# Reordering of the first chunk's start-up: early weight units, first-unit split, context-row copies and folded-weight store

A Trainium2 kernel in raw Bass, reviewed for correctness before it was run.

## The reference

~~~python
import jax, jax.numpy as jnp
from jax import lax
import numpy as np
D_MODEL = 1024
BATCH = 1
SEQ = 2048
DEPTH = 1
D_MIX = D_MODEL
D_POOL = D_MIX // 2
D_SGU = D_MIX - D_POOL
POOL_WINDOWS = (2, 4, 8, 16)
N_POOL_GROUPS = len(POOL_WINDOWS)
POOL_GROUP = D_POOL // N_POOL_GROUPS
N_SGU_HEADS = 4
SGU_HEAD = D_SGU // N_SGU_HEADS
CHUNK = 128
SPLITS = (D_POOL, 2 * D_POOL, 2 * D_POOL + D_SGU, 2 * D_POOL + 2 * D_SGU)
D_IN_PROJ = 2 * D_POOL + 3 * D_SGU
DEEPNORM_ALPHA = (2.0 * DEPTH) ** 0.25
DEEPNORM_BETA = (8.0 * DEPTH) ** -0.25
LN_EPS = 1e-5
kernel_name = "hybrid_pool_sgu_deepnorm_adaln"
def _layer_norm(x):
    xf = x.astype(jnp.float32)
    mu = jnp.mean(xf, axis=-1, keepdims=True)
    var = jnp.mean(jnp.square(xf - mu), axis=-1, keepdims=True)
    return ((xf - mu) * lax.rsqrt(var + LN_EPS)).astype(x.dtype)
def _pool_mixer(xa, w_pool, pool_scale):
    B, S, _ = xa.shape
    xg = xa.reshape(B, S, N_POOL_GROUPS, POOL_GROUP)
    cs = jnp.cumsum(xg.astype(jnp.float32), axis=1)
    cs = jnp.pad(cs, ((0, 0), (1, 0), (0, 0), (0, 0)))
    t = jnp.arange(S)
    pooled = []
    for g, w in enumerate(POOL_WINDOWS):
        lo = jnp.maximum(t + 1 - w, 0)
        cs_g = cs[:, :, g, :]
        win_sum = cs_g[:, 1:] - cs_g[:, lo]
        count = (t + 1 - lo).astype(jnp.float32)
        pooled.append(win_sum / count[None, :, None])
    pooled = jnp.stack(pooled, axis=2).astype(xa.dtype) - xg
    y = jnp.einsum('bsgc,gcd->bsgd', pooled, w_pool)
    return y.reshape(B, S, D_POOL) * pool_scale
def _sgu_mixer(u, v, ln_g, ln_b, w_s, b_s):
    B, S, _ = u.shape
    n_chunks = S // CHUNK
    v = v.reshape(B, n_chunks, CHUNK, N_SGU_HEADS, SGU_HEAD)
    v = _layer_norm(v) * ln_g + ln_b
    causal = jnp.tril(jnp.ones((CHUNK, CHUNK), dtype=bool))
    w = jnp.where(causal[None], w_s, 0)
    mixed = jnp.einsum('hts,bnshd->bnthd', w, v) + jnp.transpose(b_s)[:, :, None]
    return u * mixed.reshape(B, S, D_SGU)
def _hybrid_layer(x, c, w_ada, b_ada, w_in, w_pool, pool_scale,
                  sgu_ln_g, sgu_ln_b, w_sgu, b_sgu, w_out, ln_g, ln_b):
    mod = jax.nn.silu(c) @ w_ada + b_ada
    shift, scale, gate = jnp.split(mod, 3, axis=-1)
    h = _layer_norm(x) * (1 + scale[:, None]) + shift[:, None]
    proj = h @ w_in
    xa, ga, u, v, gb = jnp.split(proj, SPLITS, axis=-1)
    ya = _pool_mixer(xa, w_pool, pool_scale) * jax.nn.silu(ga)
    yb = _sgu_mixer(jax.nn.gelu(u, approximate=False), jax.nn.gelu(v, approximate=False),
                    sgu_ln_g, sgu_ln_b, w_sgu, b_sgu) * jax.nn.silu(gb)
    y = jnp.concatenate([ya, yb], axis=-1) @ w_out
    z = DEEPNORM_ALPHA * x + gate[:, None] * y
    return _layer_norm(z) * ln_g + ln_b
def setup_inputs(seed: int = 0) -> dict:
    key = jax.random.key(seed)
    ks = jax.random.split(key, 16)
    f32 = jnp.float32
    x = jax.random.normal(ks[0], (BATCH, SEQ, D_MODEL), f32)
    c = jax.random.normal(ks[1], (BATCH, D_MODEL), f32)
    w_ada = jax.random.normal(ks[2], (DEPTH, D_MODEL, 3 * D_MODEL), f32) * (0.5 * D_MODEL ** -0.5)
    b_ada = jax.random.normal(ks[3], (DEPTH, 3 * D_MODEL), f32) * 0.02
    w_in = jax.random.normal(ks[4], (DEPTH, D_MODEL, D_IN_PROJ), f32) * D_MODEL ** -0.5
    w_pool = jax.random.normal(ks[5], (DEPTH, N_POOL_GROUPS, POOL_GROUP, POOL_GROUP), f32) * POOL_GROUP ** -0.5
    pool_scale = 1.0 + 0.1 * jax.random.normal(ks[6], (DEPTH, D_POOL), f32)
    sgu_ln_g = 1.0 + 0.1 * jax.random.normal(ks[7], (DEPTH, N_SGU_HEADS, SGU_HEAD), f32)
    sgu_ln_b = 0.02 * jax.random.normal(ks[8], (DEPTH, N_SGU_HEADS, SGU_HEAD), f32)
    w_sgu = jax.random.normal(ks[9], (DEPTH, N_SGU_HEADS, CHUNK, CHUNK), f32) * CHUNK ** -0.5
    b_sgu = 1.0 + 0.1 * jax.random.normal(ks[10], (DEPTH, N_SGU_HEADS, CHUNK), f32)
    w_out = jax.random.normal(ks[11], (DEPTH, D_MIX, D_MODEL), f32) * (D_MIX ** -0.5 * DEEPNORM_BETA)
    ln_g = 1.0 + 0.1 * jax.random.normal(ks[12], (DEPTH, D_MODEL), f32)
    ln_b = 0.02 * jax.random.normal(ks[13], (DEPTH, D_MODEL), f32)
    return {"x": x, "c": c, "w_ada": w_ada, "b_ada": b_ada, "w_in": w_in,
            "w_pool": w_pool, "pool_scale": pool_scale, "sgu_ln_g": sgu_ln_g,
            "sgu_ln_b": sgu_ln_b, "w_sgu": w_sgu, "b_sgu": b_sgu, "w_out": w_out,
            "ln_g": ln_g, "ln_b": ln_b}
def reference(x, c, w_ada, b_ada, w_in, w_pool, pool_scale, sgu_ln_g, sgu_ln_b,
              w_sgu, b_sgu, w_out, ln_g, ln_b):
    for l in range(DEPTH):
        x = _hybrid_layer(x, c, w_ada[l], b_ada[l], w_in[l], w_pool[l], pool_scale[l],
                          sgu_ln_g[l], sgu_ln_b[l], w_sgu[l], b_sgu[l], w_out[l],
                          ln_g[l], ln_b[l])
    return x
_drawn_inputs = setup_inputs
def setup_inputs(seed=0):
    import zlib
    import numpy as np
    out = dict(_drawn_inputs(seed))
    spreads = {}
    factors = {'b_ada': 8.0,
     'pool_scale': 8.0,
     'sgu_ln_g': 8.0,
     'sgu_ln_b': 64.0,
     'b_sgu': 8.0,
     'ln_b': 2.772}
    for name, (base, spread) in spreads.items():
        noise = np.random.default_rng([zlib.crc32(name.encode()), seed]).standard_normal(out[name].shape)
        drawn = base * np.exp(spread * noise) if base else spread * noise
        out[name] = __import__('jax').numpy.asarray(drawn.astype(out[name].dtype))
    for name, factor in factors.items():
        out[name] = (out[name] * factor).astype(out[name].dtype)
    return out
~~~

## The kernel before

This version passed the check below.

Parts that the change does not touch are left out, as marked.

~~~python
from contextlib import ExitStack
import concourse.bass as bass
from concourse import mybir
ALU = mybir.AluOpType
ACT = mybir.ActivationFunctionType
F32 = mybir.dt.float32
F32R = mybir.dt.float32r
P = 128
T = 512
TILES = T // P
G = 4
WINDOWS = (2, 4, 8, 16)
HALO = 16
EPS = 1e-5
V_UNITS = 4
IN_UNITS = V_UNITS + 4 * G
OUT_UNITS = 8
UNITS = IN_UNITS + OUT_UNITS
FAST = (1, 2)
PRODUCTS = 7
FAST_UNITS = IN_UNITS + 2 * PRODUCTS
PARTS = ((0, 0, 0, 0), (0, 1, 1, 0), (1, 2, 2, 0), (1, 3, 3, 0), (2, 4, 0, 0), (2, 5, 1, 0), (3, 6, 2, 1), (3, 7, 3, 1),
         (4, 4, 0, 1), (4, 5, 1, 1), (5, 6, 0, 1), (5, 7, 1, 1), (6, 4, 2, 1), (6, 4, 2, 0), (6, 5, 3, 1), (6, 5, 3, 0))
READ_IN = {IN_UNITS + 3 + 2 * i: i for i in range(PRODUCTS - 1)}
LATE_IN = {25: 0, 26: 1, 27: 2, 28: 3}
PREP_LOAD_IN = {(0, 18): 0, (0, 19): 1, (0, 27): 2, (1, 6): 3}
GATE_IN = {(0, 23): 0, (0, 26): 1, (1, 2): 2, (1, 8): 3}
SUMS_IN = {(0, 24): 0, (1, 0): 1, (1, 4): 2, (1, 9): 3}
PREP_STORE_IN = {(0, 25): 0, (1, 2): 1, (1, 6): 2, (1, 11): 3}
F_SLOTS = 2
S_SLOTS = 4
AHEAD = 2
MOD_COLS = 16
SGU_AFTER = (8, 10, 14, 17)
MIX_IN = (9, 11, 15, 19)
YS_IN = (10, 12, 16, 20)
FIRST_SGU_AFTER = (10, 11, 14, 17)
FIRST_MIX_IN = (11, 12, 15, 19)
FIRST_YS_IN = (11, 12, 16, 20)
EARLY = (0, 4, 5, 6, 1, 2, 3, 7)
EARLY_CHANNEL = (4, 5, 6)
EARLY_LANDING = {0: 2, 4: 0, 5: 1, 6: 3, 1: 2, 2: 0, 3: 1, 7: 3}
FIRST_LOOP = 8
XA_UNITS = tuple(V_UNITS + 4 * g for g in range(G))
FOLD_AFTER = {6: 1, 8: 2, 10: 3}
XA_ALONE = (12, 16)
GATE_BIAS_IN = 15
GATE_HIGH_IN = 16
LAST_SPLITS_IN = {18: (20,), 19: (21, 22), 20: (23, 24, 25, 26, 27)}
LAST_ORDER = ((0, 0, (0, 1, 2)), (1, 0, (0, 1, 2)), (0, 0, (3,)), (1, 0, (3,)), (0, 1, (0, 1, 2, 3)),
              (1, 1, (0, 1, 2, 3)), (2, 0, (0, 1, 2, 3)), (2, 1, (0, 1, 2, 3)), (3, 0, (0, 1, 2, 3)))
LAST_DONE = ((0, 0), (1, 0), (0, 1), (1, 1), (2, 0), (2, 1), (3, 0), (3, 1), (3, 2))
QUARTER = 256
LAST_GATED_FROM = 11
X_LOAD_IN = 6
X_STATS_IN = {10: 0, 11: 1, 12: 2, 13: 3}
X_ROWS_IN = 14
X_TURN_AFTER = 15
X_STORE_IN = 15
X_CENTRE_IN = {19: (0, 1), 20: (2, 3), 21: (4, 5), 22: (6, 7)}
H_IN = {20: (0, 1), 21: (2, 3), 22: (4, 5), 23: (6, 7)}
FAST_X_LOAD_IN = 2
FAST_X_STATS_IN = {5: 0, 6: 1, 7: 2, 8: 3}
FAST_X_ROWS_IN = 9
FAST_X_TURN_AFTER = 9
FAST_X_STORE_IN = 10
FAST_X_CENTRE_IN = {13: (0,), 14: (1, 2), 15: (3,), 16: (4,), 17: (5,), 18: (6,), 19: (7,)}
ROWS_BACK = 2
FAST_H_IN = {24: (0,), 26: (1,), 29: (2,), 30: (3,)}
NEXT_H_IN = {0: (4, 5), 1: (6, 7)}
M_SLOTS = 8
GATE_UNITS = 8
PE_MODS = (0, 1)
DVE_MODS = tuple(m for m in range(MOD_COLS) if m not in PE_MODS)
WARM_UP = 10
V_C, V_SHIFT, V_SCALE, V_PS, V_LG, V_LB, V_ROWS = 0, 8, 16, 24, 28, 32, 36
class Steps:
    def __init__(self, sem, per_chunk):
        self.sem, self.per_chunk, self.n = sem, per_chunk, per_chunk
    def begin(self, chunk):
        assert self.n == self.per_chunk
        self.chunk, self.n = chunk, 0
    def then(self, eng, instruction):
        self.n += 1
        instruction.then_inc(self.sem, 1)
        eng.wait_ge(self.sem, self.chunk * self.per_chunk + self.n)
def hybrid_layer(nc, x, x_channels, w_units, mod_units, vectors, b_gate, ln_g, ln_b, b_sgu, w_pool, w_sgu, out):
    D = x.shape[1]
    KT = D // P
    HALF = D // 2
    CHUNKS = x.shape[0] // T
    ALPHA = 2.0 ** 0.25
# ... lines 93 to 95 left out
    token_rows = nc.dram_tensor("token_rows", [2 * TILES, P], F32).ap()
    low_units = nc.dram_tensor("low_units", [IN_UNITS, P, D], F32).ap()
    out_units = nc.dram_tensor("out_units", [PRODUCTS, 2, P, D], F32).ap()
    xa_units = nc.dram_tensor("xa_units", [G, P, D], F32).ap()
    with ExitStack() as ctx:
        def sb(name, shape, dt=F32):
            return ctx.enter_context(nc.sbuf_tensor(name, shape, dt))
        def sem(name):
            return ctx.enter_context(nc.semaphore(name))
# ... lines 105 to 116 left out
        E = sb("sgu_bias", [P, G, P])
        ident, ones = sb("identity", [P, P]), sb("ones", [P, P])
        ones_high = yH[:, KT - 1, 0:P]
        X = sb("xa", [P, HALO + T])
        S = [sb("sum_a", [P, HALO + T]), sb("sum_b", [P, HALO + T])]
# ... lines 122 to 155 left out
        bgate_row = wS[0:1, :]
        rows_turned = vec_rows[0:2 * TILES, :]
        A = ctx.enter_context(nc.psum_tensor("bank_a", [P, 4, T], F32))
        B = ctx.enter_context(nc.psum_tensor("bank_b", [P, 4, T], F32))
        w_landed = [sem(f"w_landed{i}") for i in range(2 * F_SLOTS)]
        early_landed = w_landed[:F_SLOTS] + [sem("w_landed_gate_rows"), sem("w_landed_spare")]
        m_landed = [sem(f"m_landed{i}") for i in range(M_SLOTS)]
        xn_landed = [sem(f"xn_landed{j}") for j in range(TILES)]
        z_landed = [sem(f"z_landed{j}") for j in range(TILES)]
        z_stored = [sem(f"z_stored{j}") for j in range(TILES)]
        vec_landed, small_landed, rows_landed = sem("vec_landed"), sem("small_landed"), sem("rows_landed")
        wsgu_landed, bgate_landed = sem("wsgu_landed"), sem("b_gate_landed")
        const_ready, ident_zero, mask_ready = sem("const_ready"), sem("ident_zero"), sem("mask_ready")
        x_rstd, v_rstd, z_rstd = sem("x_rstd_ready"), sem("v_rstd_ready"), sem("z_rstd_ready")
        w_high, w_low = sem("w_high_ready"), sem("w_low_ready")
        unit_done = sem("unit_done")
        low_stored = [sem(f"w_low_stored{i}") for i in range(S_SLOTS)]
        v_low_stored, v0_low_stored = sem("v_w_low_stored"), sem("v0_w_low_stored")
        low_landed = [sem(f"w_low_landed{i}") for i in range(S_SLOTS)]
        vec_turned, vec_ready = sem("vec_turned"), sem("vec_ready")
        c_tanh, c_ready = sem("c_tanh_ready"), sem("c_ready")
        mod_multiplied, mod_used = sem("mod_unit_used_by_tensor"), sem("mod_unit_used_by_vector")
        gate_added = sem("gate_unit_added")
        mod_ready, c_row_summed, c_row_ready = sem("mod_ready"), sem("c_row_summed"), sem("c_row_ready")
        last_gated = sem("last_weights_gated")
        wt_high, wt_low = sem("wt_high_ready"), sem("wt_low_ready")
        e_done, e_ready = sem("e_done"), sem("e_ready")
        bias_halved = sem("sgu_bias_halved")
        folded, fold_copied = sem("xa_folded"), sem("xa_folded_copied")
        xa_landed = [sem(f"xa_landed{i}") for i in range(len(XA_ALONE))]
        xa_stored, pool_landed = sem("xa_stored"), sem("w_pool_landed")
# ... lines 187 to 243 left out
        def early_bank(k):
            return (0, 2, 2)[k] if k < 3 else 3
        def early_w(unit):
            if unit < V_UNITS:
                return tuple(t[:, 2 * unit:2 * unit + 2, :].rearrange("p a b -> p (a b)") for t in (yH, yL))
            return wH[:, unit % S_SLOTS, :], wL[:, unit % S_SLOTS, :]
        def early_float(unit):
            return (wF[:, 0, :], wF[:, 1, :], gateB[:, :], wS[:, :])[EARLY_LANDING[unit]]
        def landing(c, n):
# ... lines 253 to 264 left out
        def w_float(c, n):
# ... lines 266 to 270 left out
            return gv[:, 2 * (slot - F_SLOTS):2 * (slot - F_SLOTS) + 2, :].rearrange("p j t -> p (j t)")
        def xa_float(g):
            return w_float(0, XA_UNITS[g])
        def fold_banks(g):
# ... lines 275 to 315 left out
        def _(sp):
            def load_w(c, n):
# ... lines 318 to 325 left out
                if held and low_loaded(*held[-1]):
                    sp.wait_ge(w_high, base(held[-1][0]) + held[-1][1] + 1)
                elif held:
                    sp.wait_ge(w_low, lows(*held[-1]))
                else:
                    sp.wait_ge(w_low, len(EARLY))
                if first and n == XA_UNITS[1] + F_SLOTS:
                    sp.wait_ge(xa_stored, 32)
                if c in FAST and n >= IN_UNITS:
                    if c == FAST[0] and n == IN_UNITS:
# ... lines 336 to 341 left out
                sp.dma_start(w_float(c, n), source).then_inc(w_landed[slot], 16)
            def store_xa(g):
                sp.wait_ge(fold_copied, g + 1)
                sp.dma_start(xa_units[g], xa_float(g)).then_inc(xa_stored, 16)
            def store_low(n):
                sp.wait_ge(w_low, max(n + 1, len(EARLY)))
                stored = low_stored[n % S_SLOTS] if n >= V_UNITS else v_low_stored if n else v0_low_stored
                sp.dma_start(low_units[n], w_of(0, n)[1].bitcast(F32)).then_inc(stored, 16)
            def prep_load(q):
                if q == 0:
                    sp.wait_ge(w_low, XA_ALONE[-1] + 1)
                if q == 1:
                    sp.wait_ge(sgu_done, G)
# ... lines 355 to 368 left out
            def load_m(m):
                before = m - M_SLOTS
                if before in PE_MODS:
                    sp.wait_ge(mod_multiplied, PE_MODS.index(before) + 1)
                elif before >= 0:
                    sp.wait_ge(mod_used, DVE_MODS.index(before) + 1)
                sp.dma_start(m_slot(m), mod_units[m]).then_inc(m_landed[m_sem(m)], 16)
            def load_early(unit):
                i = EARLY_LANDING[unit]
                held = [u for u in EARLY[:EARLY.index(unit)] if EARLY_LANDING[u] == i]
                if held:
                    sp.wait_ge(w_low, EARLY.index(held[-1]) + 1)
                sp.dma_start(early_float(unit), w_units[unit]).then_inc(early_landed[i], 16)
            for j in range(TILES):
                if j == TILES - 1:
# ... lines 384 to 386 left out
            load_early(0)
            load_m(2)
            load_m(3)
            load_early(4)
            sp.dma_start(wpF[:, :].rearrange("p (g d) -> p g d", g=G),
                         w_pool.rearrange("g c d -> c g d")).then_inc(pool_landed, 16)
            load_m(4)
            load_m(5)
            load_early(5)
            load_early(6)
            load_m(6)
            load_m(7)
            load_early(1)
            for m in range(8, 12):
                load_m(m)
            store_xa(0)
            sp.wait_ge(xa_stored, 16)
            load_early(2)
            sp.dma_start(wt[:, :], w_sgu).then_inc(wsgu_landed, 16)
            sp.dma_start(bsguB[:, :], b_sgu.broadcast_to([P, G * P])).then_inc(small_landed, 16)
            for m in range(12, MOD_COLS):
                load_m(m)
            load_early(3)
            load_early(7)
            for m in range(MOD_COLS, MOD_COLS + GATE_UNITS):
                load_m(m)
            sp.wait_ge(w_low, len(EARLY))
            sp.dma_start(bgate_row, b_gate).then_inc(bgate_landed, 16)
            def chunk(c, first, last):
                _, x_rows_in, _, _ = x_tables(c)
                for n in range(V_UNITS if first else 0, units(c)):
# ... lines 418 to 431 left out
                    if first and n == UNITS - 1:
                        sp.wait_ge(xa_stored, G * 16)
                    if (c, n) in PREP_STORE_IN:
                        prep_store(PREP_STORE_IN[c, n])
# ... lines 436 to 489 left out
        def _(pool):
            nc.gpsimd.memset(ident[:, :], 0.0).then_inc(ident_zero, 1)
            nc.gpsimd.memset(ones[:, :], 1.0).then_inc(const_ready, 1)
            nc.gpsimd.memset(minus_half[:, :], -0.5).then_inc(const_ready, 1)
            nc.gpsimd.memset(halo[:, :, :], 0.0).then_inc(const_ready, 1)
# ... lines 495 to 532 left out
        def _(act):
            def early_high(unit):
                i = EARLY_LANDING[unit]
                nth = sum(1 for u in EARLY[:EARLY.index(unit) + 1] if EARLY_LANDING[u] == i)
                act.wait_ge(early_landed[i], nth * 16)
                nc.scalar.activation(early_w(unit)[0], early_float(unit), ACT.Copy).then_inc(w_high, 1)
            def split_high(c, n):
                c, n = own(c, n)
# ... lines 541 to 548 left out
                if c == 0 and n in XA_ALONE:
                    act.wait_ge(fold_copied, XA_UNITS.index(n) + 1)
                else:
                    act.wait_ge(w_landed[landing(c, n)], landed_at(c, n))
                nc.scalar.activation(w_of(c, n)[0], w_float(c, n), ACT.Copy).then_inc(w_high, 1)
            def h_evacuate(c, k):
                shift, scale = modc[:, k // 2, k % 2:k % 2 + 1], modc[:, k // 2, 2 + k % 2:3 + k % 2]
# ... lines 556 to 559 left out
                    bank = B[:, early_bank(k), :]
                    nc.scalar.activation(hH[:, k, :], bank, ACT.Identity, bias=shift, scale=scale).then_inc(h_high, 1)
                    nc.scalar.activation(hF[k % 2], bank, ACT.Identity, bias=shift, scale=scale).then_inc(h_full, 1)
                else:
                    act.wait_ge(xT_ready, (c - 1) * KT + k + 1)
                    act.wait_ge(unit_done, base(c - 1) + IN_UNITS)
                    act.wait_ge(h_low, c * KT + k - 1)
                    nc.scalar.activation(hF[k % 2], xT[:, k, :], ACT.Identity, bias=shift, scale=scale)
                    nc.scalar.activation(hH[:, k, :], xT[:, k, :], ACT.Identity, bias=shift, scale=scale)\
                        .then_inc(h_high, 1)
            nc.scalar.dma_start(vec_rows[:, :], vectors).then_inc(vec_landed, 16)
            act.wait_ge(vec_turned, 1)
            nc.scalar.activation(cols[:, :], B[:, 3, 0:V_ROWS], ACT.Copy).then_inc(vec_ready, 1)
            act.wait_ge(vec_ready, 1)
            nc.scalar.activation(ctanh[:, :], cols[:, V_C:V_C + KT], ACT.Tanh, scale=0.5).then_inc(c_tanh, 1)
            for half in range(2):
                act.wait_ge(c_row_summed, half + 1)
                nc.scalar.activation(c_row[:, half * T:(half + 1) * T], A[:, half, :], ACT.Copy).then_inc(c_row_ready, 1)
            for j in range(TILES - 1):
                act.wait_ge(x_offset, j + 1)
                nc.scalar.activation(xn[:, j, :], xn[:, j, :], ACT.Identity, bias=xoff[:, j:j + 1],
                                     scale=xrs[:, j:j + 1]).then_inc(x_ready, 1)
            def fold_copy(g):
                act.wait_ge(folded, g + 1)
                for half, bank in enumerate(fold_banks(g)):
                    done = nc.scalar.activation(xa_float(g)[:, half * T:(half + 1) * T], bank, ACT.Copy)
                done.then_inc(fold_copied, 1)
                act.wait_ge(fold_copied, g + 1)
            early_high(0)
            h_evacuate(0, 0)
            h_evacuate(0, 1)
            fold_copy(0)
            early_high(4)
            early_high(5)
            early_high(6)
            h_evacuate(0, 2)
            early_high(1)
            h_evacuate(0, 3)
            early_high(2)
            h_evacuate(0, 4)
            h_evacuate(0, 5)
            early_high(3)
            early_high(7)
            act.wait_ge(small_landed, 16)
            nc.scalar.activation(bsguB[:, :], bsguB[:, :], ACT.Copy, scale=0.5).then_inc(bias_halved, 1)
            h_evacuate(0, 6)
            h_evacuate(0, 7)
            act.wait_ge(mask_ready, 1)
            nc.scalar.activation(ones_rounded, ones[:, :], ACT.Copy)
            nc.scalar.activation(sgu_high_row, wt[:, :], ACT.Copy).then_inc(wt_high, 1)
            act.wait_ge(unit_done, V_UNITS)
            for j in range(TILES):
                nc.scalar.activation(gv[:, j, :], A[:, j, :], ACT.Gelu).then_inc(v_gelu, 1)
            act.wait_ge(unit_done, V_UNITS + 1)
            nc.scalar.activation(X[:, HALO:], B[:, 0, :], ACT.Copy).then_inc(xa_copied, 1)
            fold_copy(1)
            split_high(0, FIRST_LOOP)
# ... lines 617 to 621 left out
            act.wait_ge(yp_ready, 1)
            nc.scalar.activation(yH[:, 0, :], yP[:, :], ACT.Copy).then_inc(yp_high, 1)
            def chunk(c, first, last):
                sgu_after, mix_in, ys_in = places(first)
                _, _, _, h_in = x_tables(c)
                for n in range(FIRST_LOOP if first else 0, IN_UNITS + 1 if last else units(c)):
                    if not last and n == x_turn_after(c) + 1:
                        act.wait_ge(x_rows_turned, c + 1)
                        nc.scalar.activation(rows_turned, A[0:2 * TILES, 0, 0:P], ACT.Copy).then_inc(rows_copied, 1)
                    if not (last and n in LAST_SPLITS_IN):
                        split_high(c, n + AHEAD)
# ... lines 633 to 641 left out
                    if n > V_UNITS and g < G:
                        act.wait_ge(unit_done, base(c) + n)
                        if step == 0:
                            wait(act, pooled, c * G + g)
                            nc.scalar.activation(X[:, HALO:], B[:, 0, :], ACT.Copy).then_inc(xa_copied, 1)
                        if step == 1:
                            wait(act, gb_gated, c * G + g)
# ... lines 649 to 657 left out
                    for g in range(G):
                        if n == V_UNITS + 4 * g + 3:
                            act.wait_ge(yp_ready, c * G + g + 1)
                            nc.scalar.activation(yH[:, g, :], y_float(c, g), ACT.Copy).then_inc(yp_high, 1)
                        if n == ys_in[g] and c not in FAST:
                            act.wait_ge(ys_ready, c * G + g + 1)
                            nc.scalar.activation(yH[:, G + g, :], mixed[:, :], ACT.Copy).then_inc(ys_high, 1)
                        if n == ys_in[g] and c in FAST:
                            act.wait_ge(ys_ready, c * G + g + 1)
                            nc.scalar.activation(aH[:, g, :], mixed[:, 0:T // 2], ACT.Copy)
                            act.wait_ge(s12_ready, FAST.index(c) * G + g + 1)
                            nc.scalar.activation(yH[:, G + g, :], s12, ACT.Copy).then_inc(ys_high, 1)
                    if c in FAST and n in LATE_IN:
                        g = LATE_IN[n]
                        act.wait_ge(unit_done, base(c) + IN_UNITS + 4)
                        act.wait_ge(s34_ready, FAST.index(c) * G + g + 1)
                        nc.scalar.activation(yH[:, g, :], s34[:, g, :], ACT.Copy).then_inc(s34_high, 1)
                    if last and n in LAST_SPLITS_IN:
                        for unit in LAST_SPLITS_IN[n]:
                            if unit < IN_UNITS + 4:
                                split_high(c, unit)
                            else:
                                i = unit - IN_UNITS - 4
                                act.wait_ge(last_gated, i + 1)
                                nc.scalar.activation(lastH[:, i, :], xn[:, i, :], ACT.Copy).then_inc(last_high, 1)
                    if first and n == GATE_HIGH_IN:
                        act.wait_ge(gate_added, GATE_UNITS + 1)
                        nc.scalar.activation(ones_high, ones[:, :], ACT.Copy)
                        nc.scalar.activation(gate_high_row, gateB[:, :], ACT.Copy).then_inc(gate_high, 1)
                    if first and n == IN_UNITS - 1:
                        act.wait_ge(gate_summed, 2)
                        for half, bank in enumerate((A[:, 0, :], B[:, 0, :])):
                            nc.scalar.activation(gateB[:, half * HALF:(half + 1) * HALF], bank, ACT.Copy)\
                                .then_inc(gate_ready, 1)
                    if not last and n in h_in:
                        for k in h_in[n]:
                            h_evacuate(c + 1, k)
                    if c - 1 in FAST and n in NEXT_H_IN:
                        for k in NEXT_H_IN[n]:
                            h_evacuate(c, k)
            run_chunks(chunk)
        @block.vector
        def _(dve):
            vec = nc.vector
            def early_low(unit):
                dve.wait_ge(w_high, EARLY.index(unit) + 1)
                high, low = early_w(unit)
                vec.tensor_tensor(low, early_float(unit), high.bitcast(F32), ALU.subtract).then_inc(w_low, 1)
            def split_low(c, n):
                c, n = own(c, n)
                if low_loaded(c, n):
                    return
                dve.wait_ge(w_high, base(c) + n + 1)
                if c == 0:
                    dve.wait_ge(low_stored[n % S_SLOTS], min(n // S_SLOTS - 1, IN_UNITS // S_SLOTS - 1) * 16)
                high, low = w_of(c, n)
                vec.tensor_tensor(low, w_float(c, n), high.bitcast(F32), ALU.subtract).then_inc(w_low, 1)
            def h_split(c, k):
                dve.wait_ge(h_high, c * KT + k + 1)
                if c == 0:
                    dve.wait_ge(h_full, k + 1)
                vec.tensor_tensor(hL[:, k, :], hF[k % 2], hH[:, k, :].bitcast(F32), ALU.subtract).then_inc(h_low, 1)
            def aggregate(steps, out_stats, in_stats, last_stats):
                steps.then(dve, last_stats)
# ... lines 722 to 731 left out
            def x_normalise(c, k):
                dve.wait_ge(token_rows_landed, c * 32)
                dve.wait_ge(xT_landed[k // 2], c * 16)
                vec.tensor_tensor(xT[:, k, :], xT[:, k, :], meanB, ALU.subtract).then_inc(x_centred, 1)
                dve.wait_ge(x_centred, (c - 1) * KT + k + 1)
                vec.tensor_tensor(xT[:, k, :], xT[:, k, :], rstdB, ALU.mult).then_inc(xT_ready, 1)
            def mod_sum(m):
                m_wait(dve, m)
                if DVE_MODS.index(m) == 0:
                    dve.wait_ge(c_row_ready, 2)
                vec.scalar_tensor_tensor(out=m_slot(m), in0=m_slot(m), scalar=1.0, in1=c_row, op0=ALU.mult,
                                         op1=ALU.mult, accum_out=mod_at(m)).then_inc(mod_used, 1)
# ... lines 744 to 756 left out
            def mod_cols_of(k):
                for m in (2 * k, 2 * k + 1):
                    if m in PE_MODS:
                        dve.wait_ge(mod_multiplied, PE_MODS.index(m) + 1)
                    else:
                        dve.wait_ge(mod_used, DVE_MODS.index(m) + 1)
                for m in (2 * k, 2 * k + 1):
                    bias = cols[:, V_SHIFT + m % 2 * KT + k:V_SHIFT + m % 2 * KT + k + 1]
                    total = mod_total(m)[:, 0:1] if m in PE_MODS else mod_at(m)
                    done = vec.tensor_tensor(mod_at(m), total, bias, ALU.add)
                done.then_inc(mod_ready, 1)
            dve.wait_ge(x_rstd, TILES)
            vec.tensor_scalar(xn[:, TILES - 1, :], xn[:, TILES - 1, :], xmv[:, TILES - 1, 0:1],
                              xrs[:, TILES - 1:TILES], ALU.subtract, ALU.mult).then_inc(x_last, 1)
            mod_cols_of(0)
            early_low(0)
            mod_sum(2)
            h_split(0, 0)
            mod_sum(3)
            mod_cols_of(1)
            h_split(0, 1)
            early_low(4)
            mod_sum(4)
            mod_sum(5)
            mod_cols_of(2)
            early_low(5)
            early_low(6)
            h_split(0, 2)
            early_low(1)
            mod_sum(6)
            mod_sum(7)
            mod_cols_of(3)
            mod_sum(8)
            mod_sum(9)
            mod_cols_of(4)
            h_split(0, 3)
            early_low(2)
            mod_sum(10)
            mod_sum(11)
            mod_cols_of(5)
            h_split(0, 4)
# ... lines 798 to 828 left out
            dve.wait_ge(wt_high, 1)
            vec.tensor_tensor(sgu_low_row, wt[:, :], sgu_high_row.bitcast(F32), ALU.subtract).then_inc(wt_low, 1)
            def sgu_bias():
                dve.wait_ge(e_done, 1)
# ... lines 833 to 887 left out
            def mix(c, g):
                dve.wait_ge(ys_summed, c * G + g + 1)
                dve.wait_ge(u_gelu, c * G + g + 1)
                vec.tensor_tensor(mixed[:, :], mixed[:, :], ug[:, :], ALU.mult).then_inc(ys_mixed, 1)
            def y_low(c, g, high, low, row, src):
                dve.wait_ge(high, c * G + g + 1)
                if c == 0 and g == 0 and row == 0:
                    dve.wait_ge(v0_low_stored, 16)
                elif c == 0 and row > 1:
                    dve.wait_ge(v_low_stored, (V_UNITS - 1) * 16)
                if c in FAST and src is mixed:
                    vec.tensor_tensor(aL[:, g, :], mixed[:, 0:T // 2], aH[:, g, :].bitcast(F32), ALU.subtract)
                    src = s12
                vec.tensor_tensor(yL[:, row, :], src[:, :], yH[:, row, :].bitcast(F32), ALU.subtract).then_inc(low, 1)
            def late_low(c, g):
                dve.wait_ge(s34_high, FAST.index(c) * G + g + 1)
                vec.tensor_tensor(yL[:, g, :], s34[:, g, :], yH[:, g, :].bitcast(F32), ALU.subtract).then_inc(s34_low, 1)
            def gate_weights(q):
                dve.wait_ge(gate_ready, 2)
# ... lines 907 to 1007 left out
            def chunk(c, first, last):
# ... lines 1009 to 1022 left out
                for n in range(FIRST_LOOP if first else 0, IN_UNITS + 1 if last else units(c)):
# ... lines 1024 to 1080 left out
                    if last and n in LAST_SPLITS_IN:
                        for unit in LAST_SPLITS_IN[n]:
                            if unit < IN_UNITS + 4:
                                split_low(c, unit)
                            else:
                                i = unit - IN_UNITS - 4
                                dve.wait_ge(last_high, i + 1)
                                vec.tensor_tensor(lastL[:, i, :], xn[:, i, :], lastH[:, i, :].bitcast(F32),
                                                  ALU.subtract).then_inc(last_low, 1)
                    if n == V_UNITS + 1:
                        v_norm_of(c, 1)
# ... lines 1092 to 1167 left out
        def _(pe):
# ... lines 1169 to 1199 left out
                pe.wait_ge(vec_ready, 1)
                pe.wait_ge(c_ready, 1)
                m_wait(pe, m)
                for a in range(KT):
                    last = mm(mod_total(m), m_slot(m)[:, a * P:(a + 1) * P],
                              csilu[:, a:a + 1].broadcast_to([P, P]), start=(a == 0), stop=(a == KT - 1))
                last.then_inc(mod_multiplied, 1)
            def c_as_row():
                pe.wait_ge(c_ready, 1)
                for half in range(2):
                    for i in range(G):
                        k = half * G + i
                        last = mm(A[:, half, i * P:(i + 1) * P], csilu[:, k:k + 1].broadcast_to([P, P]), ident[:, :],
                                  start=True, stop=True)
                    last.then_inc(c_row_summed, 1)
            def warm(n):
                for _ in range(n):
                    mm(A[:, 2, 0:P], ident[:, :], ones[:, :], start=True, stop=True)
            def sgu_bias():
                pe.wait_ge(wt_low, 1)
                pe.wait_ge(v_gelu, TILES)
                mm(A[:, 3, :], ones_rounded, sgu_high_row, start=True, stop=False)
                mm(A[:, 3, :], ones_rounded, sgu_low_row, start=False, stop=True).then_inc(e_done, 1)
            def fold_xa(g):
                if g == 0:
                    pe.wait_ge(pool_landed, 16)
                    pe.wait_ge(w_landed[0], 16)
                    pe.wait_ge(h_full, 1)
                    pe.wait_ge(mod_ready, mod_column(1))
                elif g == 1:
                    pe.wait_ge(w_landed[0], landed_at(0, XA_UNITS[g]))
                    pe.wait_ge(v_gelu, 2)
                else:
# ... lines 1233 to 1241 left out
            def turn_x_rows(c):
# ... lines 1243 to 1245 left out
                nc.tensor.transpose(A[0:2 * TILES, 0, 0:P], xmv[:, :, :].rearrange("p j s -> p (j s)"),
                                    ident[:, :]).then_inc(x_rows_turned, 1)
            def sgu_product(c, h):
                pe.wait_ge(v_norm, (c + 1) * TILES)
                if c == 0 and h == 1:
                    pe.wait_ge(e_ready, 1)
                wait(pe, ys_summed, c * G + h - 1)
                cut = slice(h * P, (h + 1) * P)
                for j in range(TILES):
                    last = mm(A[:, 2 + h % 2, j * P:(j + 1) * P], gv[:, j, cut], wt[:, cut],
                              start=True, stop=True)
                last.then_inc(sgu_done, 1)
            def early_v(k, passes):
                q = k // 2
                return token_unit(early_w(q), q, (2 * q, 2 * q + 1), A, hH, hL, parts=(k % 2,), passes=passes)
            def early_channel(unit, ks):
                pe.wait_ge(w_low, EARLY.index(unit) + 1)
                pe.wait_ge(h_low, ks[-1] + 1)
                return channel_unit(early_w(unit), B[:, unit - V_UNITS, :], ks)
            def early_high_passes(k):
                pe.wait_ge(h_high, k + 1)
                pe.wait_ge(w_low, EARLY.index(k // 2) + 1)
                early_v(k, (0, 1))
            def early_low_pass(k):
                pe.wait_ge(h_low, k + 1)
                return early_v(k, (2,))
            xa, ga, u = EARLY_CHANNEL
            pe.wait_ge(vec_landed, 16)
            pe.wait_ge(const_ready, 4)
            nc.tensor.transpose(B[:, 3, 0:V_ROWS], vec_rows[:, :], ident[0:V_ROWS, 0:V_ROWS]).then_inc(vec_turned, 1)
            c_as_row()
            warm(WARM_UP)
            pe.wait_ge(x_ready, 1)
            turn(0, 0)
            turn(1, 0)
            mod_own(0)
            pe.wait_ge(x_ready, 2)
            turn(0, 1)
            turn(1, 1)
            mod_own(1)
            pe.wait_ge(x_ready, 3)
            turn(0, 2)
            turn(1, 2)
            pe.wait_ge(x_last, 1)
            turn(0, TILES - 1).then_inc(x_turned, 1)
            turn(1, TILES - 1).then_inc(x_turned, 1)
            early_high_passes(0)
            early_low_pass(0)
            fold_xa(0)
            early_high_passes(1)
            turn_x(2)
            early_low_pass(1).then_inc(unit_done, 1)
            early_channel(xa, (0, 1))
            early_channel(ga, (0, 1))
            pe.wait_ge(h_full, 3)
            early_channel(u, (0, 1))
            early_channel(xa, (2,))
            early_channel(ga, (2,))
            early_high_passes(2)
            early_low_pass(2)
            turn_x(3)
            early_channel(u, (2,))
            early_high_passes(3)
            early_low_pass(3).then_inc(unit_done, 1)
            early_channel(xa, (3,))
            early_channel(ga, (3,))
            turn_x(4)
            early_channel(u, (3,))
            early_high_passes(4)
# ... lines 1315 to 1332 left out
            early_low_pass(7).then_inc(unit_done, 1)
            early_channel(xa, (7,)).then_inc(unit_done, 1)
            early_channel(ga, (7,)).then_inc(unit_done, 1)
            early_channel(u, (7,)).then_inc(unit_done, 1)
            fold_xa(FOLD_AFTER[V_UNITS + len(EARLY_CHANNEL) - 1])
            sgu_bias()
# ... lines 1339 to 1348 left out
            def last_products(c):
                pe.wait_ge(yp_ready, (c + 1) * G)
                pe.wait_ge(ys_summed, (c + 1) * G)
                for j, half, parts in LAST_ORDER:
# ... lines 1353 to 1355 left out
                    for i in parts:
                        if half == 0 and j == 0:
                            pe.wait_ge(yp_low, c * G + i + 1)
                            pe.wait_ge(ys_low, c * G + i + 1)
                            pe.wait_ge(w_low, lows(c, IN_UNITS + i))
                        if half == 1 and j == 0:
                            pe.wait_ge(last_low, i + 1)
# ... lines 1363 to 1401 left out
            def chunk(c, first, last):
                sgu_after, _, _ = places(first)
                for n in range(V_UNITS + len(EARLY_CHANNEL) if first else 0, IN_UNITS if last else units(c)):
                    w = w_of(c, n)
                    if low_loaded(c, n):
                        pe.wait_ge(w_high, base(c) + n + 1)
                        pe.wait_ge(low_landed[(base(c) + n) % S_SLOTS], low_loads(c, n) * 16)
                    else:
                        pe.wait_ge(w_low, lows(c, n))
                    if n < V_UNITS:
                        if n == 0:
                            if c - 1 in FAST:
                                pe.wait_ge(part_read, FAST.index(c - 1) * len(PARTS) + 4)
                            else:
                                pe.wait_ge(z_added, classic(c) * 2 * TILES - TILES)
                        pe.wait_ge(h_low, c * KT + 2 * n + 2)
                        token_unit(w, n, (2 * n, 2 * n + 1), A, hH, hL).then_inc(unit_done, 1)
                    elif n < IN_UNITS:
# ... lines 1420 to 1424 left out
                        elif c - 1 in FAST:
                            last_part = max(p for p in range(len(PARTS)) if PARTS[p][1] == TILES + bank)
                            pe.wait_ge(part_read, FAST.index(c - 1) * len(PARTS) + last_part + 1)
                        else:
                            pe.wait_ge(z_added, classic(c - 1) * 2 * TILES + TILES + bank + 1)
# ... lines 1430 to 1466 left out
def kernel(x, c, w_ada, b_ada, w_in, w_pool, pool_scale, sgu_ln_g, sgu_ln_b, w_sgu, b_sgu, w_out, ln_g, ln_b):
# ... lines 1468 to 1508 left out
    handles = [nc.dram_tensor("in_" + name, a.shape, mybir.dt.from_np(a.dtype), kind="ExternalInput").ap()
               for name, a in arrays.items()]
    out = nc.dram_tensor("out", x[0].shape, F32, kind="ExternalOutput").ap()
# ... lines 1512 to 1515 left out
~~~

## The change

The change shortens the start of the first chunk. The low part of the first weight unit is computed in two halves so that TensorE can start on its first half sooner, and the copies of the context row move behind the x normalisation on ScalarE. Unit 5 (ga) is split and multiplied ahead of unit 4 (xa), because xa must wait for its weights to be folded with the pool matrix. The store of the folded unit moves to the ScalarE queue, and the warm-up matmuls are dropped.

~~~diff
--- before.py
+++ after.py
@@ -36,9 +36,9 @@
 YS_IN = (10, 12, 16, 20)
 FIRST_SGU_AFTER = (10, 11, 14, 17)
 FIRST_MIX_IN = (11, 12, 15, 19)
 FIRST_YS_IN = (11, 12, 16, 20)
-EARLY = (0, 4, 5, 6, 1, 2, 3, 7)
+EARLY = (0, 5, 4, 6, 1, 2, 3, 7)
 EARLY_CHANNEL = (4, 5, 6)
 EARLY_LANDING = {0: 2, 4: 0, 5: 1, 6: 3, 1: 2, 2: 0, 3: 1, 7: 3}
 FIRST_LOOP = 8
 XA_UNITS = tuple(V_UNITS + 4 * g for g in range(G))
@@ -71,9 +71,8 @@
 M_SLOTS = 8
 GATE_UNITS = 8
 PE_MODS = (0, 1)
 DVE_MODS = tuple(m for m in range(MOD_COLS) if m not in PE_MODS)
-WARM_UP = 10
 V_C, V_SHIFT, V_SCALE, V_PS, V_LG, V_LB, V_ROWS = 0, 8, 16, 24, 28, 32, 36
 class Steps:
     def __init__(self, sem, per_chunk):
         self.sem, self.per_chunk, self.n = sem, per_chunk, per_chunk
@@ -167,8 +166,9 @@
         wsgu_landed, bgate_landed = sem("wsgu_landed"), sem("b_gate_landed")
         const_ready, ident_zero, mask_ready = sem("const_ready"), sem("ident_zero"), sem("mask_ready")
         x_rstd, v_rstd, z_rstd = sem("x_rstd_ready"), sem("v_rstd_ready"), sem("z_rstd_ready")
         w_high, w_low = sem("w_high_ready"), sem("w_low_ready")
+        first_half_low = sem("first_w_first_half_low_ready")
         unit_done = sem("unit_done")
         low_stored = [sem(f"w_low_stored{i}") for i in range(S_SLOTS)]
         v_low_stored, v0_low_stored = sem("v_w_low_stored"), sem("v0_w_low_stored")
         low_landed = [sem(f"w_low_landed{i}") for i in range(S_SLOTS)]
@@ -398,9 +398,8 @@
             load_m(7)
             load_early(1)
             for m in range(8, 12):
                 load_m(m)
-            store_xa(0)
             sp.wait_ge(xa_stored, 16)
             load_early(2)
             sp.dma_start(wt[:, :], w_sgu).then_inc(wsgu_landed, 16)
             sp.dma_start(bsguB[:, :], b_sgu.broadcast_to([P, G * P])).then_inc(small_landed, 16)
@@ -571,11 +570,8 @@
             act.wait_ge(vec_turned, 1)
             nc.scalar.activation(cols[:, :], B[:, 3, 0:V_ROWS], ACT.Copy).then_inc(vec_ready, 1)
             act.wait_ge(vec_ready, 1)
             nc.scalar.activation(ctanh[:, :], cols[:, V_C:V_C + KT], ACT.Tanh, scale=0.5).then_inc(c_tanh, 1)
-            for half in range(2):
-                act.wait_ge(c_row_summed, half + 1)
-                nc.scalar.activation(c_row[:, half * T:(half + 1) * T], A[:, half, :], ACT.Copy).then_inc(c_row_ready, 1)
             for j in range(TILES - 1):
                 act.wait_ge(x_offset, j + 1)
                 nc.scalar.activation(xn[:, j, :], xn[:, j, :], ACT.Identity, bias=xoff[:, j:j + 1],
                                      scale=xrs[:, j:j + 1]).then_inc(x_ready, 1)
@@ -585,13 +581,17 @@
                     done = nc.scalar.activation(xa_float(g)[:, half * T:(half + 1) * T], bank, ACT.Copy)
                 done.then_inc(fold_copied, 1)
                 act.wait_ge(fold_copied, g + 1)
             early_high(0)
+            for half in range(2):
+                act.wait_ge(c_row_summed, half + 1)
+                nc.scalar.activation(c_row[:, half * T:(half + 1) * T], A[:, half, :], ACT.Copy).then_inc(c_row_ready, 1)
             h_evacuate(0, 0)
             h_evacuate(0, 1)
+            early_high(5)
             fold_copy(0)
+            nc.scalar.dma_start(xa_units[0], xa_float(0)).then_inc(xa_stored, 16)
             early_high(4)
-            early_high(5)
             early_high(6)
             h_evacuate(0, 2)
             early_high(1)
             h_evacuate(0, 3)
@@ -702,8 +702,13 @@
             def early_low(unit):
                 dve.wait_ge(w_high, EARLY.index(unit) + 1)
                 high, low = early_w(unit)
                 vec.tensor_tensor(low, early_float(unit), high.bitcast(F32), ALU.subtract).then_inc(w_low, 1)
+            def first_low(half):
+                dve.wait_ge(w_high, 1)
+                high, low = [t[:, half * T:(half + 1) * T] for t in early_w(0)]
+                vec.tensor_tensor(low, early_float(0)[:, half * T:(half + 1) * T], high.bitcast(F32), ALU.subtract)\
+                    .then_inc((first_half_low, w_low)[half], 1)
             def split_low(c, n):
                 c, n = own(c, n)
                 if low_loaded(c, n):
                     return
@@ -768,19 +773,20 @@
             dve.wait_ge(x_rstd, TILES)
             vec.tensor_scalar(xn[:, TILES - 1, :], xn[:, TILES - 1, :], xmv[:, TILES - 1, 0:1],
                               xrs[:, TILES - 1:TILES], ALU.subtract, ALU.mult).then_inc(x_last, 1)
             mod_cols_of(0)
-            early_low(0)
+            first_low(0)
             mod_sum(2)
             h_split(0, 0)
             mod_sum(3)
             mod_cols_of(1)
+            first_low(1)
             h_split(0, 1)
+            early_low(5)
+            mod_sum(4)
             early_low(4)
-            mod_sum(4)
             mod_sum(5)
             mod_cols_of(2)
-            early_low(5)
             early_low(6)
             h_split(0, 2)
             early_low(1)
             mod_sum(6)
@@ -1211,11 +1217,8 @@
                         k = half * G + i
                         last = mm(A[:, half, i * P:(i + 1) * P], csilu[:, k:k + 1].broadcast_to([P, P]), ident[:, :],
                                   start=True, stop=True)
                     last.then_inc(c_row_summed, 1)
-            def warm(n):
-                for _ in range(n):
-                    mm(A[:, 2, 0:P], ident[:, :], ones[:, :], start=True, stop=True)
             def sgu_bias():
                 pe.wait_ge(wt_low, 1)
                 pe.wait_ge(v_gelu, TILES)
                 mm(A[:, 3, :], ones_rounded, sgu_high_row, start=True, stop=False)
@@ -1263,9 +1266,12 @@
                 pe.wait_ge(h_low, ks[-1] + 1)
                 return channel_unit(early_w(unit), B[:, unit - V_UNITS, :], ks)
             def early_high_passes(k):
                 pe.wait_ge(h_high, k + 1)
-                pe.wait_ge(w_low, EARLY.index(k // 2) + 1)
+                if k == 0:
+                    pe.wait_ge(first_half_low, 1)
+                else:
+                    pe.wait_ge(w_low, EARLY.index(k // 2) + 1)
                 early_v(k, (0, 1))
             def early_low_pass(k):
                 pe.wait_ge(h_low, k + 1)
                 return early_v(k, (2,))
@@ -1273,9 +1279,8 @@
             pe.wait_ge(vec_landed, 16)
             pe.wait_ge(const_ready, 4)
             nc.tensor.transpose(B[:, 3, 0:V_ROWS], vec_rows[:, :], ident[0:V_ROWS, 0:V_ROWS]).then_inc(vec_turned, 1)
             c_as_row()
-            warm(WARM_UP)
             pe.wait_ge(x_ready, 1)
             turn(0, 0)
             turn(1, 0)
             mod_own(0)
@@ -1294,10 +1299,10 @@
             fold_xa(0)
             early_high_passes(1)
             turn_x(2)
             early_low_pass(1).then_inc(unit_done, 1)
+            early_channel(ga, (0, 1))
             early_channel(xa, (0, 1))
-            early_channel(ga, (0, 1))
             pe.wait_ge(h_full, 3)
             early_channel(u, (0, 1))
             early_channel(xa, (2,))
             early_channel(ga, (2,))
~~~

## The check

The check is the build for the chip, then a run in the instruction-level simulator with its race detector on. The run must end, and the outputs must be finite and agree with the reference within bounds. The ways it can end:

A. it passes
B. a data race: two accesses to the same memory (SBUF, PSUM or DRAM) that nothing orders, a PSUM bank conflict among them
C. a semaphore race: a wait that different increments can meet, or an increment or clear that is not ordered with a wait and can change what the wait sees
D. deadlock or hang: instructions wait on each other for ever, whether the build finds the cycle, the simulator stops, or the run times out
E. NaN or inf turns up in an output or on the way
F. wrong values: finite, but they differ from the reference by more than the check allows
G. a read of memory that was never written or still holds another tile's data, or an access out of bounds
H. the build refuses the kernel: no space, an operand or instruction that the hardware rules do not allow, or a check of the builder such as low-precision accumulation
I. the chip stops the program with an error

## The review, before the run

**Split counts.**
- `EARLY` is now (0, 5, 4, 6, 1, 2, 3, 7).
- ScalarE raises `w_high` for 0, 5, 4, 6, 1, and so on.
- VectorE raises `w_low` by `first_low(1)`, then 5, 4, 6, 1. Both match `EARLY.index(unit) + 1`.
- `early_high`'s `nth` still gives 1 for units 0, 5, 4 and 6, and 2 for units 1, 2, 3 and 7. Safe.

**First unit in halves.**
- `early_v(0, ...)` uses part 0, which is columns 0 to 511, and waits `first_half_low` 1. `early_v(1, ...)` waits `w_low` 1, raised by the second half.
- `load_early(1)` overwrites `gateB` after `w_low` 1. VectorE finishes in order, so the first half has been read by then. Safe.

**Landing slots.**
- `load_early(2)` into `wF[:, 0, :]` waits `w_low` 3 (unit 4 split) and `xa_stored` 16.
- `load_early(3)` waits 2 and `load_early(7)` waits 4. Safe.

**Folded store.**
- `fold_copy(0)` ends with `act.wait_ge(fold_copied, g + 1)`, so the ScalarE DMA reads finished data.
- SP waits for 16 before it issues its own stores, so the two queues' increments of `xa_stored` never mix: 16, then 32, up to 64. Safe.

**Context row.**
- `c_as_row` fills `A[:, 0, :]` and `A[:, 1, :]`. `x_ready` no longer proves that they were copied.
- The next visible writer of A is `early_v(0)`. It waits `h_high` 1, from `h_evacuate(0, 0)`, which follows both copies on ScalarE. Turns go to B. Safe, provided `mod_total` is not in A banks 0 or 1.

**Deadlock.**
- `early_low(4)` needs `early_high(4)`, then `fold_copy(0)`, then `fold_xa(0)`. That last needs `h_full` 1, `mod_ready`, the pool weights and unit 4 landed, all produced earlier.
- `early_high(5)` needs only a load issued before SP's `xa_stored` wait. No cycle found.

**Fold banks against the ga product: least trusted.**
- `fold_xa(0)` writes `fold_banks(0)` on TensorE, and `fold_copy(0)` reads those banks on ScalarE. No visible TensorE wait before the channel products names `fold_copied`.
- In the old order the first channel product was xa. `early_channel` waited `w_low` at unit 4's count. That count needed `early_high(4)`, which followed `fold_copy(0)`. This wait also protected ga, which came second.
- Now `early_channel(ga, (0, 1))` comes first, writes `B[:, 1, :]`, and waits `w_low` 2. That count is met by `early_low(5)` after `early_high(5)`, which sits before `fold_copy(0)` on ScalarE.
- Its other wait, `h_low` 2, comes from `h_evacuate(0, 1)` and `h_split(0, 1)`, also before the copy. `early_high_passes(1)` waits only `h_high` 2 and `w_low` 1. By what is visible, `turn_x(2)` should need only `B[:, 2, :]` to be evacuated. Nothing found orders the copy before ga's first matmul.

`fold_banks` is not shown, so its banks must be inferred.
- A is fully occupied by the open v accumulation.
- `fold_xa(0)` waits `h_full` 1, which frees `B[:, 0, :]`, and `mod_ready`, which frees the bank of `mod_total`.
- `early_bank` puts k = 0, 1, 2 in banks 0, 2, 2, skipping bank 1 as if it were taken.
- This points to B banks 0 and 1 for the fold, the banks of xa and ga. If so, a matmul write to `B[:, 1, :]` is unordered with ScalarE's read of the second folded half. The Trainium skill's PSUM page calls a TensorE write with a ScalarE read of one bank and quadrant a collision, with wrong data for the reader.
- The counter-case is a fold in banks 0 and 3, which the `vec_ready` wait in `mod_own` hints at. Then ga's bank is free, and `turn_x(3)` is still covered by xa's wait.

**Numerics.** The operands and products are the same, and each bank still starts with columns 0 and 1. Removing `warm` drops only discarded results.

Chances: A 0.24, B 0.66, C 0.02, D 0.03, E 0.01, F 0.02, G 0.01, H 0.01, I 0.00.

Forecast: B.

## The result

The version failed with a data race.

~~~text
PsumBankConflict: PSUM bank conflict (core 0): PE WRITE(bank_b) and the earlier Activation READ(bank_b) both use PSUM bank 5, partitions 0-31, and nothing orders them: the earlier instruction is Activation instruction #16 and engine PE is only synchronized with Activation instructions through #14. Two engines may not access one 2048-byte PSUM bank within the same 32-partition quadrant at the same time, reads included and whether or not their bytes overlap (here partitions 0-127 on Activation and 0-127 on PE): the bank is one single-ported RAM per partition and the hardware does not arbitrate. On trn2 the NEFF runs to completion and NRT reports TRAINIUM_NC_ERROR_TYPE_PSUM_COLLISION (NRT_EXEC_COMPLETED_WITH_ERR, code 1004), a colliding read can return corrupted data and a colliding Activation or DVE write is mostly dropped; measured for every pairing of a PE write, an Activation read or write and a DVE read or write in one block, clean across quadrants and across banks. Order the two with a semaphore wait, or put them on different banks. (neuron-cc's scheduler fences such pairs, in a pass concourse does not run; Tile serializes the accesses to each PSUM bank.)
Prior Instruction I-750 : ACT Activation out=[dt.float32@w_float_set+512:[[2048, 128], [1, 512]]] in=[dt.float32@bank_b_set+512:[[2048, 128], [1, 512]], 0, 1, 0] func=ActivationFunctionType.Copy  update:S[xa_folded_copied]++1
Current Instruction I-3693 :  PE Matmult wait:S[h_low_ready]>=2 out=[dt.float32@bank_b_set+512:[[2048, 128], [1, 512]]] in=[dt.float32r@h_high_set:[[4096, 128], [1, 512]], dt.float32r@w_high_set+1024:[[4096, 128], [1, 128]]] start_tensor_calc=True stop_tensor_calc=False tile_size=(128, 128) tile_position=(0, 0) 
~~~

## The repair

A later version passed the same check. Against the failing version:

~~~diff
--- before.py
+++ after.py
@@ -1294,18 +1294,19 @@
             pe.wait_ge(x_last, 1)
             turn(0, TILES - 1).then_inc(x_turned, 1)
             turn(1, TILES - 1).then_inc(x_turned, 1)
             early_high_passes(0)
             early_low_pass(0)
             fold_xa(0)
             early_high_passes(1)
             turn_x(2)
             early_low_pass(1).then_inc(unit_done, 1)
+            pe.wait_ge(fold_copied, 1)
             early_channel(ga, (0, 1))
             early_channel(xa, (0, 1))
             pe.wait_ge(h_full, 3)
             early_channel(u, (0, 1))
             early_channel(xa, (2,))
             early_channel(ga, (2,))
             early_high_passes(2)
             early_low_pass(2)
             turn_x(3)
~~~

## Why

The fault is an ordering that the old sequence gave for free and the new one lost. `fold_xa(0)` leaves its result in PSUM and `fold_copy(0)` copies it out on ScalarE. The tool shows the second copy reading `bank_b_set+512`, which is `B[:, 1, :]`, into `w_float_set+512` with `xa_folded_copied`++. `early_channel(ga, (0, 1))` writes the same bank, since unit 5 goes to `B[:, unit - V_UNITS, :]`. The matmul's operand `w_high_set+1024` is `wH[:, 1, :]`, unit 5's high part, and its output is `bank_b_set+512`. With A holding banks 0 to 3, `B[:, 1, :]` is bank 5.

Before the change, the first channel product was xa. It waited `w_low` 2, the old `EARLY.index(4) + 1`. That needed `early_high(4)`, which ScalarE issued after `fold_copy(0)`. ga came second on TensorE, so the same wait covered its bank although no TensorE line shown ahead of it named `fold_copied`.

After the change three edits combine:
- `EARLY = (0, 5, 4, 6, ...)` makes ga's wait `w_low` 2 and xa's wait `w_low` 3.
- `early_high(5)` moves ahead of `fold_copy(0)` on ScalarE, and `early_low(5)` ahead of `early_low(4)` on VectorE.
- `early_channel(ga, (0, 1))` moves ahead of `early_channel(xa, (0, 1))` on TensorE.

Now `w_low` 2 is reached once `early_high(5)` and `early_low(5)` have run. ga's other wait, `h_low` 2, the one printed on the matmul, comes from `h_split(0, 1)`. That follows `h_evacuate(0, 1)`, also ahead of the copy.

The numbers agree. Count ScalarE's queue with its opening `dma_start` as 1:
- `cols` is 2 and `ctanh` is 3.
- The three `xn` rows are 4 to 6, and `early_high(0)` is 7.
- The two `c_row` copies are 8 and 9.
- `h_evacuate(0, 0)` is 10 and 11, and `h_evacuate(0, 1)` is 12 and 13.
- `early_high(5)` is 14, and the two halves of `fold_copy(0)` are 15 and 16.

TensorE is "only synchronized with Activation instructions through #14", and the read is #16. The count assumes that the left-out lines of `h_evacuate` issue no further instruction, and the match supports that. The same sentence shows that `turn_x(2)` and the other left-out TensorE lines that run before this matmul add no later synchronisation with ScalarE.

The repair is one line, `pe.wait_ge(fold_copied, 1)`, in front of `early_channel(ga, (0, 1))`. In the code shown, the increment that brings `fold_copied` to 1 is `done.then_inc(fold_copied, 1)` in `fold_copy(0)`, attached to the second copy, the very read that the tool names. The wait therefore makes the read finish before ga's first matmul. This is a real order and not a way to silence the check.

It did not deadlock in the run that passed. `fold_xa(0)`, which `fold_copy(0)` needs through `folded`, stands earlier on TensorE. As far as the printed lines show, ScalarE's earlier steps need only TensorE work that also precedes the wait. Part of the reordering remains: ga still need not wait for unit 4's split.

The split of the first unit, the moved `c_row` copies, the store of `xa_units[0]` on ScalarE's queue and the removal of `warm` have no part in the fault. All of them stay in the version that passed.

The evidence does not show which bank the first half of `fold_banks(0)` uses, since the body is left out. Nor does it show whether this run would also have produced wrong values, because the checker stopped at the conflict. Putting xa back in front of ga would restore the old implied order (not run).

## On a chip

It could do harm on a chip. The Trainium skill's PSUM page reports that a TensorE write overlapping a ScalarE read of one bank and quadrant raises `PSUM_COLLISION`, with status 1004 at the end of the run, and mostly gives the reader wrong data. By the code alone, even without an overlap, a ga matmul that came first would overwrite the half of the folded weights in that bank before it was copied; whether the timing on a chip would bring either about is not shown.

## The review in hindsight

The review forecast B and named the place. The deciding step was to ask what xa's wait had meant in the old order: "This wait also protected ga, which came second." It then computed ga's wait under the new `EARLY`: "That count is met by `early_low(5)` after `early_high(5)`, which sits before `fold_copy(0)` on ScalarE." The tool's #14 and #16 are those two places, `early_high(5)` and the second half of the fold copy.

The bank itself had to be inferred, because the body of `fold_banks` is left out. The inference from `early_bank` returning 0, 2, 2 for the first three k, skipping bank 1, was borne out for the second half. The chance of 0.24 kept for a pass came from that missing body and was reasonable. No step of the review's main argument is contradicted by the result; its counter-case, a fold in banks 0 and 3, is ruled out by the tool's `bank_b_set+512`.

## What to carry to other kernels

When two consumers on one engine are swapped, list every wait that the former first one carried, and ask which hazards of the second it also covered. A wait on a count such as `w_low` 2 changes its meaning when the order of the producers changes, even though every count still matches. For each PSUM bank that is reused, find the line that orders each earlier access by another engine before the next TensorE write, and prefer a wait on a semaphore that the accessing instruction itself increments, as the repair does.
